# A change to a kernel

A Trainium2 kernel in raw Bass. Each change is traced through the code before it is run; then its result is given, and at the end why.

## The inputs

From the reference program:

~~~python
D_MODEL = 1024
BATCH = 1
SEQ = 256
DEPTH = 2
N_MIXERS = 2
PLE_DIM = 256
FFN_HIDDEN = ((8 * D_MODEL // 3 + 255) // 256) * 256
DA_HEADS = 8
DA_HEAD_DIM = D_MODEL // (2 * DA_HEADS)
Q_BLOCK = 128
NA_HEADS = 16
NA_HEAD_DIM = D_MODEL // NA_HEADS
GRID_W = 64
NA_KR = 8
NA_KC = 16
NORM_EPS = 1e-6
SUBLN_EPS = 1e-5
N_EVEN = (DEPTH + 1) // 2
N_ODD = DEPTH // 2
HEAD_DIM = 64
CONV_W = 3
A_W = D_MODEL // 2
B_W = D_MODEL - A_W
POOL_WINDOWS = (2, 4, 8, 16)
N_POOL = len(POOL_WINDOWS)
POOL_G = B_W // N_POOL
EV_IN_W = 3 * A_W + B_W
MIX_W = A_W + B_W
H_FOX = D_MODEL // (2 * HEAD_DIM)
H_MOBA = D_MODEL // (2 * HEAD_DIM)
H_ATT = H_FOX + H_MOBA
ATT_W = H_ATT * HEAD_DIM
OD_IN_W = 3 * ATT_W + H_FOX
ATTN_SCALE = HEAD_DIM ** -0.5
FOX_Q_BLOCK = 128
MOBA_BLOCK = 256
MOBA_TOPK = 3
MOBA_Q_CHUNK = 32
T5_BUCKETS = 32
T5_MAX_DIST = 128
FORGET_BIAS_INIT = 2.0
D_FF = 2816
RMS_EPS = 1e-6
_drawn_inputs = setup_inputs
def setup_inputs(seed=0):
    out = dict(first_inputs(seed))
    for name, value in second_inputs(seed + 1).items():
        if name != "x":
            out[name + "_2"] = value
    return out
def setup_inputs(seed=0):
    import zlib
    import numpy as np
    out = dict(_drawn_inputs(seed))
    spreads = {}
    factors = {'norm_ple': 5.121,
     'da_lambda_k1': 8.0,
     'da_lambda_q2': 8.0,
     'na_b_qkv': 3.552,
     'ffn_conv_b_2': 7.629}
    for name, (base, spread) in spreads.items():
        noise = np.random.default_rng([zlib.crc32(name.encode()), seed]).standard_normal(out[name].shape)
        drawn = base * np.exp(spread * noise) if base else spread * noise
        out[name] = jnp.asarray(drawn.astype(out[name].dtype))
    for name, factor in factors.items():
        out[name] = (out[name] * factor).astype(out[name].dtype)
    return out
~~~

## The kernel

This version passes the check below. Parts that the changes do not touch are left out, as marked.

~~~python
from contextlib import ExitStack
import numpy as np
import concourse.bass as bass
from concourse import mybir
F32 = mybir.dt.float32
F32R = mybir.dt.float32r
ALU = mybir.AluOpType
ACT = mybir.ActivationFunctionType
X = mybir.AxisListType.X
P = 128
D = 1024
S = 256
KT = D // P
TT = S // P
FFN = 2816
FT = FFN // P
HEADS = 16
PAIRS = HEADS // 2
# ... lines 19 to 22 left out
RING = 3
CHUNK = KT * 256
NORM_EPS = 1e-6
# ... lines 26 to 35 left out
    for layer in (0, 1):
# ... lines 37 to 49 left out
    return plan, start, tindex, at
PLAN, START, TINDEX, NCHUNKS = make_plan()
COUNT = {name: n for name, _, n in PLAN}
# ... lines 53 to 65 stand in the diff
        def sb(name, shape, dt=F32, c=ctx):
            return c.enter_context(nc.sbuf_tensor(name, shape, dt))
        def sem(name):
            return ctx.enter_context(nc.semaphore(name))
# ... lines 70 to 73 left out
        hn = sb("hn", [P, TT, D])
        xhi = sb("xhi", [P, KT, S], F32R)
        xlo = sb("xlo", [P, KT, S], F32R)
        gam = sb("gam", [P, 2, D])
        vbias = sb("vbias", [P, D])
        praw = sb("praw", [P, 2, S])
        phi = sb("phi", [P, 2, S], F32R)
        plo = sb("plo", [P, 2, S], F32R)
        col = sb("col", [P, NCOLS])
# ... lines 83 to 88 stand in the diff
        ostat = sb("ostat", [P, 3, PAIRS, TT])
        half = sb("half", [P, 16])
# ... lines 91 to 98 left out
        ctx.enter_context(nc.sbuf_tensor("bias_region", [P, HEADS * 6 * GRID_W], F32))
        with ExitStack() as c:
            hidhi = sb("hidhi", [P, FT, S], F32R, c)
            hidlo = sb("hidlo", [P, FT, S], F32R, c)
# ... lines 103 to 107 left out
            prob = sb("prob", [P, 4, TT * S], F32, c)
# ... lines 109 to 125 left out
        region = max(2 * FT * S + 6 * S, 16 * S + TT * D + 6 * TT * S + 16 * S)
        ctx.enter_context(nc.sbuf_tensor("mix_region", [P, region], F32))
        bank = [ctx.enter_context(nc.psum_tensor(f"bank{b}", [P, 512], F32)) for b in range(8)]
        w_in = [sem(f"w_in{i}") for i in range(RING)]
# ... lines 130 to 136 stand in the diff
        const_in = sem("const_in")
        gam_in = [sem(f"gam_in{i}") for i in range(2)]
# ... lines 139 to 152 left out
        ssq = sem("ssq")
        rstd_ok = sem("rstd_ok")
        hn_ok = sem("hn_ok")
        h_ok = sem("h_ok")
        tr_x = sem("tr_x")
        x_hi = sem("x_hi")
        x_lo = sem("x_lo")
# ... lines 160 to 199 left out
        ident = cst[:, C_ID:C_ID + P]
# ... lines 201 to 209 left out
        def tbank(t, n, proj=False):
            return bank[(0 if proj else 4) + 2 * t + n]
# ... lines 212 to 232 left out
        def _(sp):
            for t in range(TT):
                sp.dma_start(h[:, t, :], w["x"][t * P:(t + 1) * P, :]).then_inc(x_in, 16)
            for name, kind, n in PLAN:
                for i in range(n):
# ... lines 238 to 241 left out
                    if name[:3] == "ffn":
                        dst = [slot8(raw, c)[:, :, P * a:P * (a + 1)] for a in range(2)]
                    elif kind == "F":
                        dst = [slot8(raw, c)[:, 4 * a:4 * (a + 1), :] for a in range(2)]
                    else:
                        dst = [slot2(raw, c)[:, a:a + 1, :] for a in range(2)]
# ... lines 248 to 254 stand in the diff
        def _(gp):
            steps = [0]
            def link(ins):
                steps[0] += 1
                ins.then_inc(g_step, 1)
                gp.wait_ge(g_step, steps[0])
            gp.dma_start(cst[:], consts).then_inc(const_in, 16)
            gp.dma_start(col[:], cols).then_inc(const_in, 16)
            def load_gamma(n):
                gp.dma_start(gam[:, n % 2, :], w["gammas"][n].partition_broadcast(P)
                             ).then_inc(gam_in[n % 2], 16)
# ... lines 266 to 275 left out
            def load_neighbourhood():
# ... lines 277 to 280 left out
                gp.wait_ge(rpb_copied, 16)
                for r in range(2):
                    for m in range(6):
                        src = bass.AP(tensor=rpb_dram.tensor, offset=(m - 2 - r + 7) * width + 15,
# ... lines 285 to 303 stand in the diff
                    load_gamma(1)
                    gp.dma_start(lamv[:], w["lam"].partition_broadcast(P)).then_inc(lam_in, 16)
                    load_p(0)
                    gp.dma_start(vbias[:], w["v_bias"].partition_broadcast(P)
                                 ).then_inc(vbias_in, 16)
                    load_neighbourhood()
                    for j in range(PAIRS):
# ... lines 311 to 313 left out
                        nc.gpsimd.tensor_tensor(ostat[:, 2, j, :], ostat[:, 1, j, :],
                                                half[:, 0:2], ALU.pow).then_inc(o_rstd, 1)
                    gp.wait_ge(nab_in, 16 * 12)
                    view = nab[:].rearrange("p h (m c) -> p (h m) c", c=GRID_W)
                    mask = colmask.unsqueeze(1).to_broadcast([P, HEADS * 6, GRID_W])
                    nc.gpsimd.tensor_tensor(view, view, mask, ALU.add).then_inc(nab_ok, 1)
                rstd(NORM[f"ffn{layer}"])
                rstd(NORM[f"ple{layer}"])
# ... lines 322 to 329 stand in the diff
            gp.dma_start(pw[:], w["pool_w"].rearrange("g c d -> c g d")).then_inc(ev_in, 16)
            gp.dma_start(icnt[:], evconst).then_inc(ev_in, 16)
            link(nc.gpsimd.memset(pool[:, :, :, 0:16], 0.0))
            gp.wait_ge(copied, COPY_BASE["ev"] + 2)
            at = 0
            for level in range(4):
                n, to = 1 << level, 2 if at == 1 else 1
# ... lines 337 to 368 left out
        def _(ac):
            steps = [0]
            def link(ins):
                steps[0] += 1
                ins.then_inc(a_step, 1)
                ac.wait_ge(a_step, steps[0])
            def split(c):
                if c >= NCHUNKS:
                    return
                ac.wait_ge(w_in[c % RING], 32 * (c // RING + 1))
                if c >= RING:
                    ac.wait_ge(w_used, c - RING + 1)
                nc.scalar.copy(whi[:, c % RING, :], raw[:, c % RING, :]).then_inc(w_hi, 1)
            def split_p(layer):
                ac.wait_ge(p_in, 16 * (layer + 1))
# ... lines 384 to 408 stand in the diff
                ac.wait_ge(w_used, c + 1)
                if name == "qk1":
                    if i == 0:
                        ac.wait_ge(cst_ok, 1)
                    for f in range(2):
                        to = qk_tile(i) + f
                        ins = nc.scalar.activation(qkT[:, to, :], src[:, f * S:(f + 1) * S],
                                                   ACT.Identity, bias=pcol(COL_BQK + to),
                                                   scale=0.125 if i % 2 == 0 else 1.0)
# ... lines 418 to 430 left out
            def t_splits(name, skip=1):
                for i in range(COUNT[name] - skip):
                    split(START[name] + i + RING)
            def attention(a):
# ... lines 435 to 444 left out
                def take_T(u):
                    k = TR_BASE[a] + u
                    ac.wait_ge(prob_tr, k + 1)
                    if k >= 2:
                        ac.wait_ge(pv_out, k - 1)
                    n = 512 if a < 2 else 384
                    nc.scalar.copy(probT[:, k % 2, 0:n], bank[6][:, 0:n]).then_inc(probT_ok, 1)
# ... lines 452 to 457 left out
                def take_o(j):
                    if a == 0:
                        if j == 0:
                            ac.wait_ge(cst_ok, 1)
                        ac.wait_ge(o_tr, j + 1)
                        nc.scalar.activation(ohi[a][:, j, :], bank[6][:, 0:S], ACT.Copy,
                                             scale=pcol(COL_SUBLN)).then_inc(mix_hi, 1)
                    else:
                        ac.wait_ge(pv_out, TR_BASE[a] + 2 * j + 2)
                        nc.scalar.copy(ohi[a][:, j, :], bank[7][:, 0:S]).then_inc(mix_hi, 1)
                qk = ATTENTIONS[a][0]
                for s in range(STEPS):
                    u = s - 4
                    if a == 0:
                        if s % 2 == 0 and s >= 8:
# ... lines 473 to 485 stand in the diff
                        if s < 16:
                            copy_out(qk, s // 2)
                        if s < STEPS - 1:
                            split(START[qk] + s // 2 + RING)
            def ffn(layer):
# ... lines 491 to 496 left out
                for j in range(FT):
# ... lines 498 to 511 left out
                    else:
                        nc.scalar.activation(act[:, j % 3, :], b[:, 0:S], ACT.Silu
                                             ).then_inc(silu_ok, 1)
                        if j:
# ... lines 516 to 522 stand in the diff
            for layer in range(2):
# ... lines 524 to 547 stand in the diff
            ac.wait_ge(ya_ok, 1)
            nc.scalar.copy(xhi[:, 0:4, :], ya[:]).then_inc(mix_hi, 1)
            ac.wait_ge(pool_out, 4)
            for g in range(4):
# ... lines 552 to 562 stand in the diff
            link(nc.scalar.activation(osb_f(prob)[0], fb, ACT.Abs, bias=pcol(COL_BF)))
            link(nc.scalar.activation(osb_f(prob)[0], osb_f(prob)[0], ACT.Exp, scale=-1.0))
            nc.scalar.activation(osb_f(prob)[0], osb_f(prob)[0], ACT.Ln, bias=1.0
# ... lines 566 to 575 stand in the diff
            def link(ins):
                steps[0] += 1
                ins.then_inc(d_step, 1)
                ve.wait_ge(d_step, steps[0])
            def split(c):
                if c >= NCHUNKS:
                    return
                ve.wait_ge(w_hi, c + 1)
                nc.vector.tensor_tensor(wlo[:, c % RING, :], raw[:, c % RING, :],
                                        whi[:, c % RING, :].bitcast(F32), ALU.subtract
                                        ).then_inc(w_lo, 1)
            def split_p(layer):
# ... lines 588 to 615 stand in the diff
                sub = hi[:, 4 * i:4 * i + 4, t * P:(t + 1) * P].bitcast(F32)
                if scale is None:
# ... lines 618 to 642 stand in the diff
                            ins = nc.vector.tensor_tensor(to, tbank(t, n)[:],
                                                          vbias[:, n * 512:(n + 1) * 512], ALU.add)
# ... lines 645 to 647 left out
            def attention(a):
                base, units = SC_BASE[a], UNITS
# ... lines 650 to 683 left out
                def link_free(ins, k):
                    ins.then_inc(sc_free, 1)
                    ve.wait_ge(sc_free, k + 1)
                def normalise(u):
                    ve.wait_ge(exp_ok, base + u + 1)
# ... lines 689 to 702 stand in the diff
                    else:
                        for t in range(TT):
                            off, n = span(a, t)
# ... lines 706 to 717 left out
                def lo_out(j):
                    ve.wait_ge(mix_hi, MIX_BASE[ATTENTIONS[a][1]] + j + 1)
                    if a == 0:
                        ins = nc.vector.scalar_tensor_tensor(
                            out=olo[a][:, j, :], in0=bank[6][:, 0:S], scalar=pcol(COL_SUBLN),
                            in1=ohi[a][:, j, :].bitcast(F32), op0=ALU.mult, op1=ALU.subtract)
                    else:
                        ins = nc.vector.tensor_tensor(olo[a][:, j, :], bank[7][:, 0:S],
                                                      ohi[a][:, j, :].bitcast(F32), ALU.subtract)
                    ins.then_inc(mix_lo, 1)
                if a == 0:
                    ve.wait_ge(lam_exp, 1)
                    link(nc.vector.tensor_tensor(tiny[:, 61:62], tiny[:, 59:60], tiny[:, 58:59],
                                                 ALU.subtract))
                    link(nc.vector.tensor_scalar(tiny[:, 60:61], tiny[:, 61:62], -LAM_INIT, None,
# ... lines 733 to 748 stand in the diff
            def ffn(layer):
                name = f"ffn{layer}"
                conv = layer >= 2
                c0, base = START[name], FT * layer
                def lo(j):
                    ve.wait_ge(hid_hi, base + j + 1)
# ... lines 755 to 757 left out
                for j in range(FT):
# ... lines 759 to 771 left out
                    ve.wait_ge(silu_ok, base + j + 1)
                    if j >= 3:
                        ve.wait_ge(hid_lo, base + j - 2)
                    nc.vector.tensor_tensor(mul[:, j % 3, :], act[:, j % 3, :], b[:, S:2 * S],
                                            ALU.mult).then_inc(mul_ok, 1)
                    if j and not conv:
# ... lines 778 to 784 stand in the diff
                    out=onrm[:, 0, i * DH:(i + 1) * DH], in0=lamv[:, 2 * i, :],
                    in1=lamv[:, 2 * i + 1, :], scale=1.0, scalar=0.0, op0=ALU.mult, op1=ALU.add,
                    accum_out=tiny[:, 56 + i:57 + i])
                ins.then_inc(lam_sum, 1)
            split_p(0)
            for layer in range(2):
                qk, vn, wo = f"qk{layer}", f"v{layer}", f"wo{layer}"
                t_splits(vn)
# ... lines 793 to 817 stand in the diff
            link(nc.vector.tensor_tensor(cval[:], z[:, 4:8, :], z[:, 8:12, :], ALU.mult))
            for tap in range(3):
                for i in range(4):
# ... lines 821 to 824 left out
                    else:
                        ins = nc.vector.scalar_tensor_tensor(
# ... lines 827 to 836 left out
            ve.wait_ge(mix_hi, MIX_BASE["evout"] + 1)
            nc.vector.tensor_tensor(xlo[:, 0:4, :], ya[:], xhi[:, 0:4, :].bitcast(F32),
                                    ALU.subtract).then_inc(mix_lo, 1)
            ve.wait_ge(mix_hi, MIX_BASE["evout"] + 2)
            for g in range(4):
                ins = nc.vector.scalar_tensor_tensor(
# ... lines 843 to 855 stand in the diff
            lg, mn = osb_f(prob)
            link(nc.vector.tensor_scalar(mn, bank[cf % RING][:, 0:S], pcol(COL_BF), 0.0, ALU.add,
# ... lines 858 to 867 left out
                                  ).then_inc(f_ok, 1)
            t_splits("v3")
# ... lines 870 to 896 stand in the diff
                c = START[name] + i
                hi, lo = slot8(whi, c), slot8(wlo, c)
                pe.wait_ge(w_lo, c + 1)
                dst, cs = bank[c % RING][:, f * S:(f + 1) * S], slice(f * P, (f + 1) * P)
                for k in range(KT):
# ... lines 902 to 905 left out
                    ins = mm(dst, lo[:, k, cs], xhi[:, k, :], start=False, stop=(k == KT - 1))
                if last:
                    ins.then_inc(w_used, 1)
# ... lines 909 to 915 stand in the diff
                ts = slice(t * P, (t + 1) * P)
# ... lines 917 to 922 stand in the diff
                    for n in range(2):
                        mm(tbank(t, n, proj)[:], ah[:, k, ts], lo[:, kk, n * 512:(n + 1) * 512],
# ... lines 925 to 947 stand in the diff
                        pe.wait_ge(copied, COPY_BASE[name] + i - RING + 1)
                    f_chunk(name, i, norm_name if i == 0 else None)
            def ffn(layer, norm_name):
                for j in range(FT):
# ... lines 952 to 961 stand in the diff
                def scores(u):
                    j, m = u // 2, u % 2
                    rows = slice(DH * m, DH * (m + 1))
# ... lines 965 to 978 left out
                def transposes(u):
                    k = TR_BASE[a] + u
                    pe.wait_ge(prob_ok, k + 1)
                    if k >= 1:
                        pe.wait_ge(probT_ok, k)
                    if a == 0 and u >= 1:
                        pe.wait_ge(mix_lo, u)
                    src = prob[:, (2 * u if a == 0 else u) % 4, :]
                    for kt in range(TT):
                        for t in range(TT):
                            off, n = span(a, t)
                            if kt * P >= n:
                                continue
                            ins = nc.tensor.transpose(bank[6][:, tcol(a, kt, t):
                                                              tcol(a, kt, t) + P],
                                                      src[:, off + kt * P:off + (kt + 1) * P],
                                                      ident)
                    ins.then_inc(prob_tr, 1)
# ... lines 997 to 1027 left out
                for s in range(STEPS):
# ... lines 1029 to 1034 left out
                        scores(u)
                    if a == 0:
                        if s % 2 == 0 and s >= 8:
# ... lines 1038 to 1045 stand in the diff
                        f_tile(qk, s // 2, s % 2, s % 2 == 1)
                    else:
                        i = (s - 16) // 2
                        if s == 16:
                            pe.wait_ge(copied, COPY_BASE[qk] + 8)
                        pe.wait_ge(mix_lo, MIX_BASE[wo] + 2 * i + 2)
                        t_piece(wo, i, s % 2, ohi[a], olo[a], proj=True)
# ... lines 1053 to 1073 stand in the diff
            for g in range(4):
                pe.wait_ge(pool_ok, g + 1)
                if g == 0:
                    pe.wait_ge(ev_in, 32)
# ... lines 1078 to 1094 stand in the diff
    return (t * S, S) if a < 2 else ((0, P) if t == 0 else (P, S))
def tcol(a, kt, t):
    return kt * S + t * P if a < 2 or kt == 0 else S
# ... lines 1098 to 1110 left out
    diag = np.where(p[None, :] <= p[:, None], 0.0, MASKED)
# ... lines 1112 to 1170 left out
    for layer, (qkv, wo) in enumerate((("da_w_qkv", "da_w_o"), ("na_w_qkv", "na_w_o"))):
# ... lines 1172 to 1176 left out
    for layer in (2, 3):
# ... lines 1178 to 1186 left out
~~~

## The check

Each version is built for the chip and then run in the instruction-level simulator with its race detector on. The run must end, and the outputs must be finite and agree with the reference within bounds. A version can fail by a data race, a semaphore race, a deadlock, NaN or inf, wrong values, a read of memory that it has not written, or a refusal by the build. The simulator fills memory that was never written with NaN and refuses most reads of bytes that still belong to an earlier tile.

## Change 1, to the kernel above

~~~diff
--- before.py
+++ after.py
@@ -53,13 +53,18 @@
 NORMS = ("mix0", "ffn0", "ple0", "mix1", "ffn1", "ple1", "mid", "mix2", "ffn2", "mix3", "ffn3",
          "final")
 NORM = {name: n for n, name in enumerate(NORMS)}
+MID = NORM["mid"]
+def place(n, t):
+    return 2 * MID + 2 * t + n - MID if n in (MID, MID + 1) else 2 * n + t
 XNORM = {name: n for n, name in enumerate(m for m in NORMS if m != "mid")}
 UNITS = 2 * PAIRS
 SC_BASE = (0, UNITS, 2 * UNITS)
 TR_BASE = (0, PAIRS, PAIRS + UNITS)
+STEPS = 2 * (8 + 4)
+TAKE_O = {**{8 + 2 * j: j for j in range(PAIRS - 1)}, STEPS - 3: PAIRS - 1}
 MIX_BASE = {"wo0": 0, "wo1": 8, "evout": 16, "wo3": 18}
 ATTENTIONS = (("qk0", "wo0"), ("qk1", "wo1"), ("qk3", "wo3"))
-STEPS = 2 * (8 + 4)
+LEADING = ("gate0", "gate1", "evout", "down2")
 COPY_BASE = {"qk0": 0, "qk1": 8, "ev": 16, "qk3": 24}
 def mixer_kernel(nc, w, small, cols, consts, evconst, out):
     with ExitStack() as ctx:
@@ -83,6 +88,7 @@
         cst = sb("cst", [P, NCONST])
         lamv = sb("lamv", [P, 4, DH])
         tiny = sb("tiny", [P, 64])
+        diag = sb("diag", [P, TT, P])
         nmax = sb("nmax", [P, UNITS, TT])
         sums = sb("sums", [P, UNITS, TT])
         rsum = sb("rsum", [P, UNITS, TT])
@@ -130,7 +136,7 @@
         w_hi = sem("w_hi")
         w_lo = sem("w_lo")
         w_used = sem("w_used")
-        t0_out = sem("t0_out")
+        t_out = sem("t_out")
         x_in = sem("x_in")
         lam_in = sem("lam_in")
         vbias_in = sem("vbias_in")
@@ -248,7 +254,7 @@
                     for a in range(2):
                         sp.dma_start(dst[a], src[a]).then_inc(w_in[c % RING], 16)
             for t in range(TT):
-                sp.wait_ge(hn_ok, 4 * XNORM["final"] + 2 * t + 2)
+                sp.wait_ge(hn_ok, 2 * XNORM["final"] + t + 1)
                 sp.dma_start(out[t * P:(t + 1) * P, :], hn[:, t, :]).then_inc(store, 16)
             sp.wait_ge(store, 16 * TT)
         @block.gpsimd
@@ -285,19 +291,24 @@
                                       ap=[[size - 1, GRID_W], [rows * width, HEADS], [1, GRID_W]])
                         gp.dma_start(nab[GRID_W * r:GRID_W * (r + 1), :,
                                          GRID_W * m:GRID_W * (m + 1)], src).then_inc(nab_in, 16)
+            def rstd_tile(n, t):
+                gp.wait_ge(ssq, place(n, t) + 1)
+                link(nc.gpsimd.tensor_scalar(tiny[:, 4 + t:5 + t], tiny[:, 2 * t:2 * t + 1],
+                                             tiny[:, 2 * t + 1:2 * t + 2], NORM_EPS,
+                                             ALU.add, ALU.add))
+                nc.gpsimd.tensor_tensor(tiny[:, 6 + t:7 + t], tiny[:, 4 + t:5 + t],
+                                        half[:, 0:1], ALU.pow).then_inc(rstd_ok, 1)
+            def next_gamma(n):
+                if n + 2 < len(NORMS):
+                    if n == MID:
+                        gp.wait_ge(h_ok, 2 * place(n + 1, 1))
+                    else:
+                        gp.wait_ge(hn_ok, 2 * XNORM[NORMS[n]] + 2)
+                    load_gamma(n + 2)
             def rstd(n):
                 for t in range(TT):
-                    gp.wait_ge(ssq, 2 * n + t + 1)
-                    link(nc.gpsimd.tensor_scalar(tiny[:, 2 + t:3 + t], tiny[:, t:t + 1],
-                                                 1.0 / D, NORM_EPS, ALU.mult, ALU.add))
-                    nc.gpsimd.tensor_tensor(tiny[:, 4 + t:5 + t], tiny[:, 2 + t:3 + t],
-                                            half[:, 0:1], ALU.pow).then_inc(rstd_ok, 1)
-                if n + 2 < len(NORMS):
-                    if NORMS[n] == "mid":
-                        gp.wait_ge(h_ok, 4 * n + 4)
-                    else:
-                        gp.wait_ge(hn_ok, 4 * XNORM[NORMS[n]] + 4)
-                    load_gamma(n + 2)
+                    rstd_tile(n, t)
+                next_gamma(n)
             for layer in range(2):
                 rstd(NORM[f"mix{layer}"])
                 if layer == 0:
@@ -322,8 +333,11 @@
                 if layer == 0:
                     gp.wait_ge(w_used, START["proj0"] + 1)
                     load_p(1)
-            rstd(NORM["mid"])
-            rstd(NORM["mix2"])
+            for t in range(TT):
+                rstd_tile(MID, t)
+                rstd_tile(MID + 1, t)
+            next_gamma(MID)
+            next_gamma(MID + 1)
             gp.wait_ge(w_used, START["gate1"] + COUNT["gate1"])
             gp.dma_start(onehot[:], w["onehot"]).then_inc(t5_in, 16)
             gp.dma_start(relb[:], w["rel_bias"]).then_inc(t5_in, 16)
@@ -384,25 +398,47 @@
                 if layer:
                     ac.wait_ge(w_used, START["proj0"] + 1)
                 nc.scalar.copy(phi[:], praw[:]).then_inc(p_hi, 1)
-            def norm(name, late):
-                n = NORM[name]
-                for t in range(TT):
+            def squares(n, t):
+                name = NORMS[n]
+                for i in range(2):
                     if n == 0:
                         ac.wait_ge(x_in, 32)
                     else:
-                        ac.wait_ge(h_ok, 4 * (n - 1) + 2 * t + 2)
-                    nc.scalar.activation(hn[:, t, :], h[:, t, :], ACT.Square,
-                                         accum_out=tiny[:, t:t + 1]).then_inc(ssq, 1)
-                for c in late:
-                    split(c)
-                if name in ("mid", "final"):
-                    return
+                        ac.wait_ge(h_ok, 2 * place(n, t) - 4 + i + 1)
+                    ins = nc.scalar.activation(
+                        tbank(t, i, name in ("ffn0", "ffn1", "ffn3"))[:],
+                        h[:, t, i * 512:(i + 1) * 512], ACT.Square, scale=D ** -0.5,
+                        accum_out=tiny[:, 2 * t + i:2 * t + i + 1])
+                ins.then_inc(ssq, 1)
+            def take_x(name, t):
+                for i in range(2):
+                    ac.wait_ge(tr_x, 4 * XNORM[name] + 2 * t + i + 1)
+                    nc.scalar.copy(xhi[:, 4 * i:4 * i + 4, t * P:(t + 1) * P],
+                                   bank[4 + 2 * t + i][:].rearrange("p (k q) -> p k q", k=4)
+                                   ).then_inc(x_hi, 1)
+            def norm(name, produced=None, first=None, late=()):
+                leading = produced in LEADING
                 for t in range(TT):
-                    for i in range(2):
-                        ac.wait_ge(tr_x, 4 * XNORM[name] + 2 * t + i + 1)
-                        nc.scalar.copy(xhi[:, 4 * i:4 * i + 4, t * P:(t + 1) * P],
-                                       bank[4 + 2 * t + i][:].rearrange("p (k q) -> p k q", k=4)
-                                       ).then_inc(x_hi, 1)
+                    if first:
+                        first(t)
+                    if name == "mix2":
+                        squares(MID, t)
+                    squares(NORM[name], t)
+                    if t == 0 and leading:
+                        split(START[produced] + COUNT[produced] - 2 + RING)
+                    if leading or (t == 0 and name[:3] == "ple"):
+                        take_x(name, t)
+                    if t == 0 and name[:3] == "ple":
+                        for c in late:
+                            split(c)
+                if name[:3] == "ple":
+                    take_x(name, 1)
+                elif name != "final":
+                    if not leading:
+                        for t in range(TT):
+                            take_x(name, t)
+                    for c in late:
+                        split(c)
             def copy_out(name, i):
                 c = START[name] + i
                 src = bank[c % RING]
@@ -473,13 +509,12 @@
                             take_o((s - 8) // 2)
                         if s % 2 == 1 and 7 <= s < 23:
                             take_T((s - 7) // 2)
-                    else:
-                        if s % 2 == 1 and s >= 7 and (s - 7) // 2 < PAIRS:
-                            take_o((s - 7) // 2)
-                        if 1 <= u < units + 1:
-                            take_T(u - 1)
+                    elif 2 <= u < units + 2:
+                        take_T(u - 2)
                     if 0 <= u < units:
                         exps(u)
+                    if a > 0 and s in TAKE_O:
+                        take_o(TAKE_O[s])
                     if a == 0 and s % 2 == 1 and 7 <= s < 23:
                         square_o((s - 7) // 2)
                     if s % 2 == 1:
@@ -516,7 +551,7 @@
                             hi(j - 1)
                     split(c0 + j + RING)
                 hi(FT - 1)
-            norm("mix0", list(range(RING)))
+            norm("mix0", late=range(RING))
             ac.wait_ge(lam_sum, 2)
             nc.scalar.activation(tiny[:, 58:60], tiny[:, 56:58], ACT.Exp).then_inc(lam_exp, 1)
             split_p(0)
@@ -524,24 +559,24 @@
                 qk, vn, wo = f"qk{layer}", f"v{layer}", f"wo{layer}"
                 t_splits(vn, 0)
                 attention(layer)
-                norm(f"ffn{layer}", [START[wo] + 3 + RING])
+                norm(f"ffn{layer}", wo, late=[START[wo] + 3 + RING])
                 ffn(layer)
                 if layer == 1:
                     split_p(1)
                 t_splits(f"down{layer}")
                 last = START[f"down{layer}"] + COUNT[f"down{layer}"] - 1
-                norm(f"ple{layer}", [last + RING, last + 1 + RING])
-                t_splits(f"gate{layer}")
-                for t in range(TT):
-                    if t == 0:
-                        ac.wait_ge(t0_out, TINDEX[f"gate{layer}"] + 1)
-                    else:
-                        ac.wait_ge(w_used, START[f"gate{layer}"] + 4)
+                norm(f"ple{layer}", late=[last + RING, last + 1 + RING])
+                gate = f"gate{layer}"
+                t_splits(gate, 2)
+                def sigmoids(t):
                     for n in range(2):
+                        if 2 * t + n < 3:
+                            ac.wait_ge(t_out, 3 * TINDEX[gate] + 2 * t + n + 1)
+                        else:
+                            ac.wait_ge(w_used, START[gate] + COUNT[gate])
                         nc.scalar.activation(hn[:, t, n * 512:(n + 1) * 512], tbank(t, n)[:],
                                              ACT.Sigmoid).then_inc(g_out, 1)
-                norm("mix1" if layer == 0 else "mid", [START[f"gate{layer}"] + 3 + RING])
-            norm("mix2", [])
+                norm("mix1" if layer == 0 else "mix2", gate, sigmoids, [START[gate] + 3 + RING])
             for i in range(8):
                 copy_out("ev", i)
                 split(START["ev"] + i + RING)
@@ -552,11 +587,11 @@
                 ins = nc.scalar.activation(xhi[:, 4 + g, :], bank[4 + g][:, 0:S], ACT.Copy,
                                            scale=pcol(COL_PSCALE + g))
             ins.then_inc(mix_hi, 1)
-            t_splits("evout")
-            norm("ffn2", [START["evout"] + 3 + RING])
+            t_splits("evout", 2)
+            norm("ffn2", "evout", late=[START["evout"] + 3 + RING])
             ffn(2)
-            t_splits("down2")
-            norm("mix3", [START["down2"] + FT // 2 - 1 + RING])
+            t_splits("down2", 2)
+            norm("mix3", "down2", late=[START["down2"] + FT // 2 - 1 + RING])
             cf = START["f3"]
             split(cf + RING)
             fb = bank[cf % RING][:, 0:S]
@@ -566,10 +601,10 @@
                                  ).then_inc(f_log, 1)
             t_splits("v3", 0)
             attention(2)
-            norm("ffn3", [START["wo3"] + 3 + RING])
+            norm("ffn3", "wo3", late=[START["wo3"] + 3 + RING])
             ffn(3)
             t_splits("down3", 0)
-            norm("final", [])
+            norm("final")
         @block.vector
         def _(ve):
             steps = [0]
@@ -588,28 +623,63 @@
                 ve.wait_ge(p_hi, layer + 1)
                 nc.vector.tensor_tensor(plo[:], praw[:], phi[:].bitcast(F32), ALU.subtract
                                         ).then_inc(p_lo, 1)
-            def norm(name, late, early=()):
-                n = NORM[name]
+            def norm_tile(n, t):
+                ve.wait_ge(gam_in[n % 2], 16 * (n // 2 + 1))
+                direct = NORMS[n] in ("mid", "final")
+                if direct:
+                    ve.wait_ge(rstd_ok, place(n, t) + 1)
+                for i in range(2):
+                    half_row = slice(i * 512, (i + 1) * 512)
+                    g, hs = gam[:, n % 2, half_row], h[:, t, half_row]
+                    if direct:
+                        ins = nc.vector.scalar_tensor_tensor(
+                            out=(h if n == MID else hn)[:, t, half_row], in0=hs,
+                            scalar=tiny[:, 6 + t:7 + t], in1=g, op0=ALU.mult, op1=ALU.mult)
+                        if n == MID:
+                            ins.then_inc(h_ok, 1)
+                    else:
+                        if n:
+                            ve.wait_ge(h_ok, 2 * place(n, t) - 4 + i + 1)
+                        else:
+                            ve.wait_ge(x_in, 32)
+                        nc.vector.tensor_tensor(hn[:, t, half_row], hs, g, ALU.mult)
+                if n == MID:
+                    return
+                if not direct:
+                    ve.wait_ge(rstd_ok, place(n, t) + 1)
+                    ins = nc.vector.tensor_scalar(diag[:, t, :], ident, tiny[:, 6 + t:7 + t],
+                                                  None, ALU.mult)
+                ins.then_inc(hn_ok, 1)
+            def lo_x(name, t):
+                for i in range(2):
+                    ve.wait_ge(x_hi, 4 * XNORM[name] + 2 * t + i + 1)
+                    lo_of(xlo, xhi, t, i, None).then_inc(x_lo, 1)
+            def norm(name, produced=None, first=None, late=()):
+                leading = produced in LEADING
                 for t in range(TT):
-                    ve.wait_ge(gam_in[n % 2], 16 * (n // 2 + 1))
-                    ve.wait_ge(rstd_ok, 2 * n + t + 1)
-                    to = h if name == "mid" else hn
-                    for i in range(2):
-                        half_row = slice(i * 512, (i + 1) * 512)
-                        nc.vector.scalar_tensor_tensor(
-                            out=to[:, t, half_row], in0=h[:, t, half_row],
-                            scalar=tiny[:, 4 + t:5 + t], in1=gam[:, n % 2, half_row],
-                            op0=ALU.mult, op1=ALU.mult
-                        ).then_inc(h_ok if name == "mid" else hn_ok, 1)
-                for c in early:
-                    split(c)
-                if name not in ("mid", "final"):
-                    for t in range(TT):
-                        for i in range(2):
-                            ve.wait_ge(x_hi, 4 * XNORM[name] + 2 * t + i + 1)
-                            lo_of(xlo, xhi, t, i, None).then_inc(x_lo, 1)
-                for c in late:
-                    split(c)
+                    if first:
+                        first(t)
+                    if name == "mix2":
+                        norm_tile(MID, t)
+                    norm_tile(NORM[name], t)
+                    if leading or (t == 0 and name[:3] == "ple"):
+                        lo_x(name, t)
+                    if t == 0:
+                        if produced == "gate0":
+                            split(START[produced] + COUNT[produced] - 2 + RING)
+                        if name[:3] == "ple":
+                            for c in late:
+                                split(c)
+                if name[:3] == "ple":
+                    lo_x(name, 1)
+                elif name != "final":
+                    if not leading:
+                        for t in range(TT):
+                            lo_x(name, t)
+                    if produced and produced != "gate0":
+                        split(START[produced] + COUNT[produced] - 2 + RING)
+                    for c in late:
+                        split(c)
             def lo_of(lo, hi, t, i, scale):
                 src = bank[4 + 2 * t + i][:].rearrange("p (k q) -> p k q", k=4)
                 to = lo[:, 4 * i:4 * i + 4, t * P:(t + 1) * P]
@@ -618,25 +688,26 @@
                     return nc.vector.tensor_tensor(to, src, sub, ALU.subtract)
                 return nc.vector.scalar_tensor_tensor(out=to, in0=src, scalar=scale, in1=sub,
                                                       op0=ALU.mult, op1=ALU.subtract)
-            def t_ready(name, t):
-                if t == 0:
-                    ve.wait_ge(t0_out, TINDEX[name] + 1)
+            def t_ready(name, t, n):
+                if 2 * t + n < 3:
+                    ve.wait_ge(t_out, 3 * TINDEX[name] + 2 * t + n + 1)
                 else:
                     ve.wait_ge(w_used, START[name] + COUNT[name])
             def t_splits(name, skip=1):
                 for i in range(COUNT[name] - skip):
                     split(START[name] + i + RING)
             def update(name, proj=False):
-                for t in range(TT):
-                    t_ready(name, t)
+                def tile(t):
                     for n in range(2):
+                        t_ready(name, t, n)
                         hs = h[:, t, n * 512:(n + 1) * 512]
                         nc.vector.tensor_tensor(hs, tbank(t, n, proj)[:], hs, ALU.add
                                                 ).then_inc(h_ok, 1)
+                return tile
             def take_v(name):
                 for t in range(TT):
-                    t_ready(name, t)
                     for n in range(2):
+                        t_ready(name, t, n)
                         to = v[:, t, n * 512:(n + 1) * 512]
                         if name == "v1":
                             ve.wait_ge(vbias_in, 16)
@@ -689,14 +760,18 @@
                     link(nc.vector.reciprocal(rsum[:, u, :], sums[:, u, :]))
                     if a == 0:
                         if u % 2 == 0:
+                            for t in range(TT):
+                                off, n = span(a, t)
+                                p0 = prob[:, u % 4, off:off + n]
+                                ins = nc.vector.tensor_scalar(p0, p0, rsum[:, u, t:t + 1], None,
+                                                              ALU.mult)
+                            link(ins)
                             return
                         link(nc.vector.tensor_scalar(rsum[:, u, :], rsum[:, u, :], tiny[:, 60:61],
                                                      None, ALU.mult))
                         for t in range(TT):
                             off, n = span(a, t)
                             p0, p1 = (prob[:, (u - 1 + m) % 4, off:off + n] for m in range(2))
-                            link(nc.vector.tensor_scalar(p0, p0, rsum[:, u - 1, t:t + 1], None,
-                                                         ALU.mult))
                             ins = nc.vector.scalar_tensor_tensor(
                                 out=p0, in0=p1, scalar=rsum[:, u, t:t + 1], in1=p0,
                                 op0=ALU.mult, op1=ALU.add)
@@ -733,16 +808,16 @@
                                                  ALU.add))
                 for s in range(STEPS):
                     u = s - 4
-                    if a > 0 and s % 2 == 1 and s >= 7 and (s - 7) // 2 < PAIRS:
-                        lo_out((s - 7) // 2)
                     if 0 <= u < units:
                         bias_max(u)
+                    if a > 0 and s in TAKE_O:
+                        lo_out(TAKE_O[s])
                     if a == 0:
                         if s % 2 == 0 and s >= 8:
                             lo_out((s - 8) // 2)
                         if s % 2 == 1 and 7 <= s < 23:
                             norm_o((s - 7) // 2)
-                    if s % 2 == 0 and s >= 2:
+                    if s % 2 == 0 and 2 <= s < STEPS - 2:
                         split(START[ATTENTIONS[a][0]] + s // 2 - 1 + RING)
                     if 0 <= u < units:
                         normalise(u)
@@ -778,7 +853,7 @@
                         lo(j - 1)
                     split(c0 + j + RING)
                 lo(FT - 1)
-            norm("mix0", [1, 2], early=[0])
+            norm("mix0", late=range(RING))
             ve.wait_ge(lam_in, 16)
             for i in range(2):
                 ins = nc.vector.tensor_tensor_reduce(
@@ -793,25 +868,23 @@
                 take_v(vn)
                 split(START[vn] + 3 + RING)
                 attention(layer)
-                update(wo, proj=True)
-                norm(f"ffn{layer}", [START[wo] + 3 + RING])
+                norm(f"ffn{layer}", wo, update(wo, proj=True), [START[wo] + 3 + RING])
                 ffn(layer)
                 if layer == 1:
                     split_p(1)
-                t_splits(f"down{layer}")
-                update(f"down{layer}")
-                last = START[f"down{layer}"] + COUNT[f"down{layer}"] - 1
-                norm(f"ple{layer}", [last + RING, last + 1 + RING])
-                t_splits(f"gate{layer}")
-                for t in range(TT):
+                down, gate = f"down{layer}", f"gate{layer}"
+                t_splits(down)
+                last = START[down] + COUNT[down] - 1
+                norm(f"ple{layer}", None, update(down), [last + RING, last + 1 + RING])
+                t_splits(gate, 2)
+                def gated(t):
                     for n in range(2):
                         ve.wait_ge(g_out, 4 * layer + 2 * t + n + 1)
                         g = hn[:, t, n * 512:(n + 1) * 512]
                         link(nc.vector.tensor_tensor(g, tbank(t, n, True)[:], g, ALU.mult))
                         hs = h[:, t, n * 512:(n + 1) * 512]
                         nc.vector.tensor_tensor(hs, g, hs, ALU.add).then_inc(h_ok, 1)
-                norm("mix1" if layer == 0 else "mid", [START[f"gate{layer}"] + 3 + RING])
-            norm("mix2", [])
+                norm("mix1" if layer == 0 else "mix2", gate, gated, [START[gate] + 3 + RING])
             for i in range(6):
                 split(START["ev"] + i + RING)
             ve.wait_ge(copied, COPY_BASE["ev"] + 6)
@@ -843,13 +916,11 @@
                     out=xlo[:, 4 + g, :], in0=bank[4 + g][:, 0:S], scalar=pcol(COL_PSCALE + g),
                     in1=xhi[:, 4 + g, :].bitcast(F32), op0=ALU.mult, op1=ALU.subtract)
             ins.then_inc(mix_lo, 1)
-            t_splits("evout")
-            update("evout")
-            norm("ffn2", [START["evout"] + 3 + RING])
+            t_splits("evout", 2)
+            norm("ffn2", "evout", update("evout"), [START["evout"] + 3 + RING])
             ffn(2)
-            t_splits("down2")
-            update("down2")
-            norm("mix3", [START["down2"] + FT // 2 - 1 + RING])
+            t_splits("down2", 2)
+            norm("mix3", "down2", update("down2"), [START["down2"] + FT // 2 - 1 + RING])
             cf = START["f3"]
             split(cf + RING)
             ve.wait_ge(f_log, 1)
@@ -870,27 +941,21 @@
             take_v("v3")
             split(START["v3"] + 3 + RING)
             attention(2)
-            update("wo3", proj=True)
-            norm("ffn3", [START["wo3"] + 3 + RING])
+            norm("ffn3", "wo3", update("wo3", proj=True), [START["wo3"] + 3 + RING])
             ffn(3)
             t_splits("down3", 0)
-            update("down3")
-            norm("final", [])
+            norm("final", None, update("down3"))
         @block.tensor
         def _(pe):
             mm = nc.tensor.matmul
-            def norm(name):
-                n = XNORM[name]
-                for t in range(TT):
-                    if n == 0:
-                        pe.wait_ge(const_in, 32)
-                    for i in range(2):
-                        pe.wait_ge(hn_ok, 4 * n + 2 * t + i + 1)
-                        for k in range(4 * i, 4 * i + 4):
-                            ins = nc.tensor.transpose(
-                                bank[4 + 2 * t + i][:, (k % 4) * P:(k % 4 + 1) * P],
-                                hn[:, t, k * P:(k + 1) * P], ident)
-                        ins.then_inc(tr_x, 1)
+            def norm(name, t):
+                pe.wait_ge(hn_ok, 2 * XNORM[name] + t + 1)
+                for i in range(2):
+                    for k in range(4 * i, 4 * i + 4):
+                        ins = mm(bank[4 + 2 * t + i][:, (k % 4) * P:(k % 4 + 1) * P],
+                                 hn[:, t, k * P:(k + 1) * P], diag[:, t, :], start=True,
+                                 stop=True)
+                    ins.then_inc(tr_x, 1)
             def x_ready(name, t, i):
                 pe.wait_ge(x_lo, 4 * XNORM[name] + 2 * t + i + 1)
             def f_tile(name, i, f, last, norm_name=None):
@@ -909,7 +974,7 @@
             def f_chunk(name, i, norm_name=None):
                 for f in range(2):
                     f_tile(name, i, f, f == 1, norm_name if f == 0 else None)
-            def t_piece(name, i, t, ah, al, proj=False):
+            def t_piece(name, i, t, ah, al, proj=False, between=None):
                 c, n_chunks = START[name] + i, COUNT[name]
                 hi, lo = slot2(whi, c), slot2(wlo, c)
                 pe.wait_ge(w_lo, c + 1)
@@ -917,6 +982,17 @@
                 for kk in range(2):
                     k = 2 * i + kk
                     first, last = i == 0 and kk == 0, i == n_chunks - 1 and kk == 1
+                    if between and kk == 1:
+                        norm(between, 0)
+                    if last:
+                        for n in range(2):
+                            dst, cs = tbank(t, n, proj)[:], slice(n * 512, (n + 1) * 512)
+                            mm(dst, ah[:, k, ts], hi[:, kk, cs], start=first, stop=False)
+                            mm(dst, ah[:, k, ts], lo[:, kk, cs], start=False, stop=False)
+                            ins = mm(dst, al[:, k, ts], hi[:, kk, cs], start=False, stop=True)
+                            if 2 * t + n < 3:
+                                ins.then_inc(t_out, 1)
+                        continue
                     for n in range(2):
                         mm(tbank(t, n, proj)[:], ah[:, k, ts], hi[:, kk, n * 512:(n + 1) * 512],
                            start=first, stop=False)
@@ -925,23 +1001,26 @@
                            start=False, stop=False)
                     for n in range(2):
                         ins = mm(tbank(t, n, proj)[:], al[:, k, ts],
-                                 hi[:, kk, n * 512:(n + 1) * 512], start=False, stop=last)
+                                 hi[:, kk, n * 512:(n + 1) * 512], start=False, stop=False)
                 if t == TT - 1:
                     ins.then_inc(w_used, 1)
-                elif i == n_chunks - 1:
-                    ins.then_inc(t0_out, 1)
-            def t_op(name, ah, al, ready=None, proj=False):
-                for i in range(COUNT[name]):
-                    if ready:
-                        ready(i)
+            def t_op(name, ah, al, ready=None, proj=False, fresh=None, following=None):
+                count, lead = COUNT[name], name in LEADING
+                i = 0
+                while i < count:
+                    paired = fresh or (lead and i == count - 2)
+                    group = range(i, i + 2) if paired else range(i, i + 1)
                     for t in range(TT):
-                        t_piece(name, i, t, ah, al, proj)
-            def t_op_normed(name, norm_name):
-                for i in range(0, COUNT[name], 2):
-                    for t in range(TT):
-                        for k in range(2):
-                            x_ready(norm_name, t, 1)
-                            t_piece(name, i + k, t, xhi, xlo)
+                        if i == 0 and fresh and t == 1:
+                            norm(fresh, 1)
+                        for j in group:
+                            if fresh:
+                                x_ready(fresh, t, 1)
+                            if ready and t == 0:
+                                ready(j)
+                            halfway = lead and t == 1 and j == count - 1
+                            t_piece(name, j, t, ah, al, proj, following if halfway else None)
+                    i += len(group)
             def f_copied(name, norm_name):
                 for i in range(COUNT[name]):
                     if i >= RING:
@@ -952,10 +1031,10 @@
                     if j >= RING:
                         pe.wait_ge(mul_ok, FT * layer + j - RING + 1)
                     f_chunk(f"ffn{layer}", j, norm_name if j == 0 else None)
-            def down(layer):
+            def down(layer, following=None):
                 def ready(i):
                     pe.wait_ge(hid_lo, FT * layer + 2 * i + 2)
-                t_op(f"down{layer}", hidhi, hidlo, ready)
+                t_op(f"down{layer}", hidhi, hidlo, ready, following=following)
             def attention(a):
                 base, units = SC_BASE[a], UNITS
                 qk, wo = ATTENTIONS[a]
@@ -1038,8 +1117,8 @@
                             o_transposes((s - 8) // 2)
                         if s % 2 == 1 and 7 <= s < 23:
                             times_v((s - 7) // 2)
-                    elif 1 <= u < units + 1:
-                        transposes(u - 1)
+                    elif s == STEPS - 3:
+                        times_v(units - 1)
                     if s < 16:
                         if s % 2 == 0 and s // 2 >= RING:
                             pe.wait_ge(copied, COPY_BASE[qk] + s // 2 - RING + 1)
@@ -1053,21 +1132,29 @@
                     if a == 0:
                         if s % 2 == 0 and 6 <= s < 22:
                             transposes((s - 6) // 2)
-                    elif 1 <= u < units + 1:
-                        times_v(u - 1)
+                    else:
+                        if 2 <= u < units + 1:
+                            times_v(u - 2)
+                        if 1 <= u < units + 1:
+                            transposes(u - 1)
             for layer in range(2):
-                norm(f"mix{layer}")
-                t_op_normed(f"v{layer}", f"mix{layer}")
+                vn, mix, ple, gate = (f"{m}{layer}" for m in ("v", "mix", "ple", "gate"))
+                if layer == 0:
+                    norm(mix, 0)
+                t_op(vn, xhi, xlo, fresh=mix)
                 attention(layer)
-                norm(f"ffn{layer}")
+                for t in range(TT):
+                    norm(f"ffn{layer}", t)
                 ffn(layer, f"ffn{layer}")
                 down(layer)
                 pe.wait_ge(p_lo, layer + 1)
                 pe.wait_ge(mul_ok, FT * (layer + 1))
-                t_op(f"proj{layer}", phi, plo, proj=True)
-                norm(f"ple{layer}")
-                t_op_normed(f"gate{layer}", f"ple{layer}")
-            norm("mix2")
+                for t in range(TT):
+                    t_piece(f"proj{layer}", 0, t, phi, plo, proj=True)
+                    if t == 0:
+                        norm(ple, 0)
+                t_op(gate, xhi, xlo, fresh=ple, following="mix1" if layer == 0 else "mix2")
+            norm("mix2", 1)
             f_copied("ev", "mix2")
             pe.wait_ge(t5_in, 32)
             mm(bank[3][0:8, 0:384], relb[:], onehot[:], start=True, stop=True).then_inc(t5_row, 1)
@@ -1078,17 +1165,18 @@
                 mm(bank[4 + g][:, 0:S], pw[:, g, :], pool[:, 1 if g % 2 == 0 else 2, g, 16:16 + S],
                    start=True, stop=True).then_inc(pool_out, 1)
             pe.wait_ge(mix_lo, MIX_BASE["evout"] + 2)
-            t_op("evout", xhi, xlo)
-            norm("ffn2")
+            t_op("evout", xhi, xlo, following="ffn2")
+            norm("ffn2", 1)
             ffn(2, "ffn2")
-            down(2)
-            norm("mix3")
+            down(2, "mix3")
+            norm("mix3", 1)
             x_ready("mix3", 1, 0)
             f_tile("f3", 0, 0, True, "mix3")
-            t_op_normed("v3", "mix3")
+            t_op("v3", xhi, xlo)
             pe.wait_ge(f_ok, 2)
             attention(2)
-            norm("ffn3")
+            for t in range(TT):
+                norm("ffn3", t)
             ffn(3, "ffn3")
             down(3)
 def span(a, t):
~~~

### Trace

1. The diff, in order.
 - `place(n, t)`, `TAKE_O`, `LEADING` added; `STEPS` moved.
 - `diag` [P, 2, P] F32 added, 1 KiB per partition; `t0_out` becomes `t_out`.
 - SP waits `hn_ok` at 2X+t+1.
 - GpSimd: `rstd_tile` uses tiny 0..7; `next_gamma` waits on `hn_ok` or `h_ok`; mid and mix2 tiles interleave.
 - ScalarE: `squares` writes PSUM banks by `tbank`, `take_x` split out, norm interleaved per tile, `take_T` later, `take_o` by table.
 - VectorE: `norm_tile` writes `hn` and `diag`; `update` and `gated` run per tile; the first scaling of even units moves.
 - TensorE: norm by matmul with `diag`; three `t_out` per op; paired pieces and `following`; `times_v`/`transposes` reordered.

2. `place` values. mid is 6, so MID gives 12 and 14 and mix2 gives 13 and 15; ffn2 (n=8) gives 16, 17. The values are contiguous, so `ssq` and `rstd_ok` are counted once per tile. GpSimd calls MID t0, mix2 t0, MID t1, mix2 t1, which is 12, 13, 14, 15. The order agrees.

3. Norm arithmetic. Square with `scale=D ** -0.5` sums x²/1024 per half. GpSimd adds the two halves and eps, then takes the power. TensorE computes hn.T @ diag, which is the transpose scaled per token. Both operands are F32 in SBUF and the output is F32 in PSUM. The values match the old form.

4. `diag` reads `ident` on VectorE, and the `const_in` wait on TensorE is gone. Does anything order the DMA into `cst`? `norm_tile` waits `gam_in`, `x_in` and `rstd_ok`. A GpSimd wait on `const_in` before `rstd(mix0)` could cover it; GpSimd's lines 266 to 275 are left out. This stays open.

5. PSUM banks. For ffn0 `squares` writes banks 0..3, where wo0 was accumulated, each half after its `h_ok`, so after VectorE's read. For mix1 it writes 4..7 after `sigmoids` read them and `gated` raised `h_ok`. The norm matmul into 4+2t+i follows `hn_ok`, itself after `rstd_ok` and `ssq`. v and gate pieces on t=0 reuse banks 4 and 5 after `x_ready(fresh, 0, 1)`. No overlap is seen.

6. `following` in gate0: pieces 2 and 3 for t=0 raise `t_out` twice; t=1 runs piece 2 (`w_used` rises), then piece 3 halts at kk=1 on `norm("mix1", 0)`. That needs `hn_ok`, hence sigmoids(0) and gated(0), hence `t_out` 1 and 2 of the op, already raised. ScalarE's `split(START + 2 + RING)` needs `w_used` of piece 2, also raised. The third `t_out` comes after the halt, and only tile 1 needs it. No cycle. evout overwrites its own operand `xhi`, but only columns of t=0, while the remaining matmuls read t=1.

7. ple0. `norm(ple, 0)` follows proj piece t=0. The second late split needs the proj `w_used`, raised after piece t=1, which itself waits `w_lo` and stands behind `norm(ple, 0)`. Gate's t=0 needs `lo_x(name, 0)`, placed before the late splits on VectorE. It drains.

8. `h_ok` counts. Increments: wo0 1..4, down0 5..8, gate0 9..12, wo1 13..16, down1 17..20. Then in norm mix2 on VectorE: gated(0) 21, 22; MID t0 23, 24; gated(1) 25, 26; MID t1 27, 28. Readers use `2 * place(n, t) - 4 + i + 1`: MID t0 21, 22; mix2 t0 23, 24; MID t1 25, 26; mix2 t1 (place 15) 27, 28. All agree. The next increments are evout's 29..32.

9. GpSimd in `next_gamma(MID)`: `gp.wait_ge(h_ok, 2 * place(n + 1, 1))`. With n=6 this is 2·place(7, 1) = 2·15 = 30. The old wait was 4n+4 = 28, the last MID write. The new one lacks the -4+2 of the readers and asks for two more increments. Can 29 and 30 arrive?

10. They come only from `update("evout")` tile 0, which waits `t_out` of evout. TensorE reaches evout only after `pe.wait_ge(t5_in, 32)` and `pe.wait_ge(pool_ok, g + 1)`. `t5_in` is raised by `gp.dma_start(onehot...)` and the `relb` load, both issued by GpSimd after `next_gamma(MID)` and `next_gamma(MID + 1)`. The pool work is also later on GpSimd. So GpSimd waits for evout, and TensorE waits at `t5_in` for GpSimd. Neither moves.

11. Is there another path to 30? VectorE between norm mix2 and evout does splits, `cval` and tap work, and the `ya` subtraction. The printed `h_ok` increments are only in `update`, `gated` and MID's `norm_tile`. The old code's 28 with 4(n-1)+2t+2 readers confirms the total. The cycle holds on every schedule.

12. Other gamma waits. For n=0 the wait is `hn_ok` 2, raised by tiles 0 and 1 of mix0. For mix2 it would be 2·6+2 = 14, reached by its tile 1. These are sound; only MID's is off.

13. Attention, a > 0. At s, TensorE does `times_v(u-2)` then `transposes(u-1)`, while ScalarE does `take_T(u-2)` earlier in the same step, fed by the transposes of the step before. At s=21, u=17 and `times_v(15)` is in the `STEPS - 3` branch; `take_T(15)` falls at u=17, and `take_o(7)` follows it in that step. The order drains. For a=0 the even-unit scaling ends with `link(ins)` before the odd unit reads p0; its result is the same.

14. Weighing. The unseen `const_in` order is a possible data race at the start, but depends on omitted lines and is plausibly covered. The `h_ok` wait for 30, with 28 reachable, is certain. Forecast: the engines hang between mix2 and evout, a deadlock.

Verdict before the run: it deadlocks (chance of passing: 3 in 100).

### Result

The version deadlocked.

~~~text
DeadlockException: Deadlock detected!
simulate(): machine quiescent with 60 timeline(s) still parked — deadlock:
  core 0 I-2649: parked on SemWait { wait: SyncWait { sync_type: semaphore, id: 132, ant_name: Some("x_hi"), wait_mode: sem_ge_imm, wait_value: Some(3), wait_reg: None }, receive_overhead_ns: 7 }
  core 0 I-4671: parked on SemWait { wait: SyncWait { sync_type: semaphore, id: 104, ant_name: Some("w_lo"), wait_mode: sem_ge_imm, wait_value: Some(1), wait_reg: None }, receive_overhead_ns: 29 }
[cut]
~~~

## Trying a fix

The printed part of the cut message shows an earlier fault than the one in steps 9 and 10. The wait for `x_hi` 3 is VectorE's `lo_x("mix0", 1)`; the wait for `w_lo` 1 is TensorE's first piece of v0. The new `t_op` runs that piece before `norm(fresh, 1)`. But for mix0 both other engines take tile 1 before their `late` splits: chunk 0 waits for tile 1's transpose, and the transpose waits for chunk 0. A repair can split after tile 0, as the ple norms do, which keeps TensorE's overlap. The wait of step 9 would hang later: `h_ok` stands at 28 after mid, so 30 must lose 2. Step 4's order is likely there, but `diag` now needs it on VectorE, so the removed `const_in` wait returns there.

~~~diff
--- before.py
+++ after.py
@@ -66,4 +66,5 @@
 ATTENTIONS = (("qk0", "wo0"), ("qk1", "wo1"), ("qk3", "wo3"))
 LEADING = ("gate0", "gate1", "evout", "down2")
+EARLY = ("mix0", "ple0", "ple1")
 COPY_BASE = {"qk0": 0, "qk1": 8, "ev": 16, "qk3": 24}
 def mixer_kernel(nc, w, small, cols, consts, evconst, out):
@@ -302,5 +303,5 @@
                 if n + 2 < len(NORMS):
                     if n == MID:
-                        gp.wait_ge(h_ok, 2 * place(n + 1, 1))
+                        gp.wait_ge(h_ok, 2 * place(n + 1, 1) - 2)
                     else:
                         gp.wait_ge(hn_ok, 2 * XNORM[NORMS[n]] + 2)
@@ -427,10 +428,10 @@
                     if t == 0 and leading:
                         split(START[produced] + COUNT[produced] - 2 + RING)
-                    if leading or (t == 0 and name[:3] == "ple"):
+                    if leading or (t == 0 and name in EARLY):
                         take_x(name, t)
-                    if t == 0 and name[:3] == "ple":
+                    if t == 0 and name in EARLY:
                         for c in late:
                             split(c)
-                if name[:3] == "ple":
+                if name in EARLY:
                     take_x(name, 1)
                 elif name != "final":
@@ -643,4 +644,5 @@
                         else:
                             ve.wait_ge(x_in, 32)
+                            ve.wait_ge(const_in, 32)
                         nc.vector.tensor_tensor(hn[:, t, half_row], hs, g, ALU.mult)
                 if n == MID:
@@ -663,13 +665,13 @@
                         norm_tile(MID, t)
                     norm_tile(NORM[name], t)
-                    if leading or (t == 0 and name[:3] == "ple"):
+                    if leading or (t == 0 and name in EARLY):
                         lo_x(name, t)
                     if t == 0:
                         if produced == "gate0":
                             split(START[produced] + COUNT[produced] - 2 + RING)
-                        if name[:3] == "ple":
+                        if name in EARLY:
                             for c in late:
                                 split(c)
-                if name[:3] == "ple":
+                if name in EARLY:
                     lo_x(name, 1)
                 elif name != "final":
~~~

Chunks 0 to 2 are split after tile 0, so v0's first pieces run and TensorE reaches `norm("mix0", 1)`; splits below `RING` need no `w_used`. Tile 1 squares in banks 6 and 7 while v0 fills 4 and 5. GpSimd's wait becomes 28, the last mid write. The added `const_in` wait depends only on two loads issued at the start. What remains is a race or bound in the reordered attention, partly in left-out lines; passing is likelier than not. Chance of passing: 77 in 100.

The patched version passed the check.

The run shows that the patched version ends with agreeing outputs; it was not run on a chip. It does not prove any hunk alone. `EARLY` cures the first hang and the `- 2` the later one. The added `const_in` wait rests on a guess at left-out GpSimd lines and may be more order than needed. TensorE's overlap stays; tile 1's squares for `mix0` now follow the three splits. Splitting after tile 0 is not the only repair: issuing both `mix0` norms before `t_op`, with the `norm(fresh, 1)` inside it skipped for `mix0`, would also break the cycle.

## Why change 1 failed

The rule comes from the code: each engine runs its waits in order, so a cycle among those waits hangs on every schedule. The Trainium skill's page on debugging hangs names unsatisfiable semaphore waits as a kernel-level cause, so a chip would hang too (not run).

Before the change, TensorE issued both tiles' transposes before any v0 piece, and ScalarE split before its takes. The old `4 * n + 4` asked for no more than mid supplied.

The trace in hindsight. The outcome was reached by a wrong cause: steps 9 to 11 find a real cycle, but the failing run stops before it. Step 14 is false: "the engines hang between mix2 and evout"; they hang in the first norm and the first `t_piece` of `v0`. Steps 5 to 7 traced banks, gate0 and ple0 but not the first norm with its late splits. Step 4's doubt rests on left-out GpSimd lines, and the patched version, which adds a wait on VectorE, does not settle it. The counts 30 and 28, 14 for mix2 and the `place` values recount correctly.

To carry over. When one engine's per-tile work is split around weight-using pieces, trace each use, the very first from zero semaphores: check that no split of a chunk which the pieces before the later tile need is queued behind a wait for that tile. Also compare each rewritten wait value with the increments possible before it.
